# A change to a kernel

A Trainium2 kernel in Tile. Each change is traced through the code before it is run; then its result is given, and at the end why.

## The inputs

From the reference program:

~~~python
D_MODEL = 1024
BATCH = 1
SEQ = 1024
DEPTH = 1
SSM_GROUP = 16
SSM_GROUPS = D_MODEL // 32
SSM_WIDTH = SSM_GROUP * SSM_GROUPS
SSM_STATE = 64
DT_MIN = 1e-3
DT_MAX = 1e-1
FOX_HEAD_DIM = 64
FOX_HEADS = D_MODEL // 128
FOX_WIDTH = FOX_HEADS * FOX_HEAD_DIM
Q_BLOCK = 128
MEM_LEN = 256
MEM_HEADS = 4
MEM_HEAD_DIM = 128
MEM_WIDTH = MEM_HEADS * MEM_HEAD_DIM
FFN_HIDDEN = -(-8 * D_MODEL // (3 * 256)) * 256
N_BRANCHES = 2
RMS_EPS = 1e-6
SPLIT_Q = SSM_WIDTH
SPLIT_K = SPLIT_Q + FOX_WIDTH
SPLIT_V = SPLIT_K + FOX_WIDTH
SPLIT_F = SPLIT_V + FOX_WIDTH
SPLIT_G = SPLIT_F + FOX_HEADS
IN_WIDTH = SPLIT_G + N_BRANCHES * D_MODEL
kernel_name = "hybrid_s5_fox_gated_block"
~~~

The reference program's inputs, by name, type and shape:

~~~text
x: float32 [1, 1024, 1024]
mem: float32 [1, 256, 1024]
norm_mix: float32 [1, 1024]
w_in: float32 [1, 1024, 4104]
b_forget: float32 [1, 8]
lam_re: float32 [1, 32, 64]
lam_im: float32 [1, 32, 64]
log_dt: float32 [1, 32]
b_re: float32 [1, 32, 64, 16]
b_im: float32 [1, 32, 64, 16]
c_re: float32 [1, 32, 16, 64]
c_im: float32 [1, 32, 16, 64]
d_skip: float32 [1, 512]
w_glu: float32 [1, 512, 2048]
w_fox_o: float32 [1, 512, 1024]
w_mix_out: float32 [1, 1024, 1024]
norm_mem_q: float32 [1, 1024]
norm_mem_kv: float32 [1, 1024]
w_mem_q: float32 [1, 1024, 512]
w_mem_kv: float32 [1, 1024, 1024]
w_mem_o: float32 [1, 512, 1024]
norm_ffn: float32 [1, 1024]
w_ffn_in: float32 [1, 1024, 5632]
w_ffn_out: float32 [1, 2816, 1024]
norm_final: float32 [1024]
~~~

## The kernel

This version passes the check below. Parts that the changes do not touch are left out, as marked.

~~~python
from collections import namedtuple
from contextlib import ExitStack
import concourse.bass as bass
import concourse.tile as tile
from concourse import mybir
from concourse.masks import make_identity
from concourse._compat import with_exitstack
F32 = mybir.dt.float32
F32R = mybir.dt.float32r
I32 = mybir.dt.int32
BF16 = mybir.dt.bfloat16
AF = mybir.ActivationFunctionType
ALU = mybir.AluOpType
AX = mybir.AxisListType
PSUM = bass.MemoryType.PSUM
DRAM = bass.MemoryType.DRAM
P = 128
D = 1024
L = 1024
NT = 8
GRP = 32
NH = 8
DH = 64
ML = 256
MH = 4
FH = 2816
EPS = 1e-6
SLOT = 1040
WSLOT = 1088
NEG = -1.0e30
PSLOT = (0, 0, 1, 2, 3, 3, 4, 5, 5, 6, 7, 8, 9, 10, 10, 11)
# ... lines 32 to 38 stand in the diff
RSLOT_LATE = (0, 1, 2, 3, 4, 4, 5, 5, 6, 6, 7, 7)
ORDER_IN = """
Fm Fn G D0 D1 D2 F0 F1 D3 F2 F3 X24 Qm Qn R-1 Tm0 Tm1 Tm2 Tm3 Em0 Em1 W0 Em2 Em3 X6 W1 K0 D4 W2 K1 Q0 M D5 W3 j0 Q1 R0 k0 F4 K2 Q2 j1 W4 k1 S0v K3 F5 Q3 R1 j2 S1v W5 k2 V0 D6 j3 S2v k3 V1 S3v F6 | F7 D7 L T00 E00 T01 E01 T02 E02 T03 E03 W6 Q4 Q5 R2
T04 E04 T05 E05 V2 D8 T06 E06 T07 E07 W7 V3 S4v S5v W8 v D9 U00 Q6 Q7 R3 S6v S7v W9 Da u00
T10 E10 T11 E11 U10 Wa T12 E12 T13 E13 Db u10 T14 E14 U20 Wb T15 E15 T16 E16 T17 E17 u20 U30 P0 u30 P1 U01 P2 u01 U11 u11 P3 U21 P4 u21 U31 P5 u31
"""
EXTRA = (5, 8, 8, 10, 11, 11, 14, 15, 15, 17, 18, 18, 21, 22, 22, 24, 24, 25, 26, 27, 28, 29, 30, 31)
MAGIC = 12582912.0
RSQRT_BITS = 1597463007.0
INV_LN2 = 1.4426950408889634
LN2_HI = 0.693359375
LN2_LO = -2.12194440e-4
INV_2PI = 0.15915494309189535
TWO_PI_1 = 6.28125
TWO_PI_2 = 1.934051513671875e-3
TWO_PI_3 = 6.283185307179586 - TWO_PI_1 - TWO_PI_2
MULT = [*range(1, 9), *range(0, 128, 8), *range(0, 1024, 128)]
EXP_C = [1.0 / 5040, 1.0 / 720, 1.0 / 120, 1.0 / 24, 1.0 / 6, 0.5, 1.0]
SIN_C = [1.0 / 6227020800, -1.0 / 39916800, 1.0 / 362880, -1.0 / 5040, 1.0 / 120, -1.0 / 6]
COS_C = [1.0 / 479001600, -1.0 / 3628800, 1.0 / 40320, -1.0 / 720, 1.0 / 24, -0.5]
def f32(ap):
    return ap.bitcast(F32)
def by_step(row, h):
    return row.rearrange("p (t c) -> p t c", t=8)[:, :, 64 * h:64 * h + 64]
def columns_of(ps):
    return ps.rearrange("p (c t) -> p t c", t=8)
class Act:
    def __init__(self, pool, tag, bufs, nk, n, kg=2, name="a", lazy=False):
        self.kg, self.width = kg, D // kg
        def mk(s, k, h):
            return pool.tile([P, D], F32R, tag=tag, bufs=bufs, name=f"{name}{s}{k}_{h}") \
                .rearrange("p (k c) -> p k c", k=kg)
        def half(h):
            for k in range(nk // kg):
                for s, t in (("h", self.hi), ("l", self.lo)):
                    t[k][h] = mk(s, k, h)
        n_h = n // self.width
        self.hi, self.lo = [[[None] * n_h for _ in range(nk // kg)] for _ in range(2)]
        self.half = half
        if not lazy:
            for t, s in ((self.hi, "h"), (self.lo, "l")):
                for k in range(nk // kg):
                    for h in range(n_h):
                        t[k][h] = mk(s, k, h)
    def rhs(self, k, h):
        return tuple(t[k // self.kg][h][:, k % self.kg, :] for t in (self.hi, self.lo))
    def tok(self, k, t, nk=1):
        h, o = divmod(t * P, self.width)
        i = k % self.kg
        return tuple(a[k // self.kg][h][:, i:i + nk, o:o + P] if nk > 1 else a[k // self.kg][h][:, i, o:o + P]
                     for a in (self.hi, self.lo))
def weave(main, side, lead=0):
    n, m, done = len(main) - lead, len(side), 0
    for i, f in enumerate(main):
        f()
        want = m if i + 1 == len(main) else max(0, (i + 1 - lead) * m // max(n, 1))
        while done < want:
            side[done]()
            done += 1
class Shared:
    def __init__(self, pool):
        self.pool = pool
    def tmp(self, name, dt=F32):
        return self.pool.tile([P, D], dt, tag="tmp", bufs=6, name=name)
    def half(self, name, dt=F32):
        return self.pool.tile([P, 512], dt, tag="half", bufs=8, name=name)
class Block:
    BANKS = {"mm": 3, "sc": 2, "pv": 2, "misc": 1}
    def __init__(self, ctx, tc):
        self.tc, self.nc = tc, tc.nc
        nc = self.nc
        self.V, self.A, self.G, self.T, self.S = nc.vector, nc.scalar, nc.gpsimd, nc.tensor, nc.sync
        self.const = ctx.enter_context(tc.tile_pool(name="const", bufs=1))
        self.small = ctx.enter_context(tc.tile_pool(name="small", bufs=3))
        self.wpool = ctx.enter_context(tc.tile_pool(name="wpool", bufs=4))
        self.dram = ctx.enter_context(tc.tile_pool(name="dram", bufs=1, space=DRAM))
# ... lines 115 to 126 left out
    def wload(self, src, pool_lo=False):
# ... lines 128 to 132 left out
        self.split(hi[:, :cols], lo[:, :cols], raw[:, :cols], pool_lo)
# ... lines 134 to 137 left out
    def mm3(self, ps, lh, ll, rh, rl, first, last):
        T = self.T
        T.matmul(ps, lh, rh, start=first, stop=False)
# ... lines 141 to 146 left out
    def split(self, hi, lo, src, pool_lo=False):
        self.A.copy(hi, src)
        (self.G if pool_lo else self.V).tensor_sub(lo, src, f32(hi))
# ... lines 150 to 193 left out
    def turned(self, ps, b, act, t):
        for i in range(0, 4, act.kg):
            hi, lo = act.tok(4 * b + i, t, act.kg)
            self.split(hi, lo, ps[:, i * P:(i + act.kg) * P].rearrange("p (k c) -> p k c", k=act.kg))
# ... lines 198 to 245 left out
def hybrid_block_kernel(ctx: ExitStack, tc: tile.TileContext, x, mem, norm_in, w_u, w_qk, w_v, w_gate, b_forget,
# ... lines 247 to 264 left out
    big = ctx.enter_context(tc.tile_pool(name="big", bufs=16))
    uT = Act(big, "big", 16, 8, L, name="u")
    with tc.tile_pool(name="ssm", bufs=1) as sp:
        s5 = S5(B, sp, ssm_par)
        with tc.tile_pool(name="xin", bufs=1) as xp:
# ... lines 270 to 272 left out
    sh = Shared(ctx.enter_context(tc.tile_pool(name="sh", bufs=1, reuse_waits="tile")))
    glu = Glu(B, sh, big, yo_d, w_glu, gate_d)
    with tc.tile_pool(name="fox", bufs=1, reuse_waits="tile") as fp:
        Fox(B, fp, sh, uT, w_qk, w_v, b_forget[0], cum_d, rd_d, att_d).run(
            glu, mix_sums(B, sh, w_mix_out, ms_d), y_operands(B, lambda h: sh.tmp("fr") if h is not None else (
                sh.half("fh", F32R), sh.half("fl", F32R)), y_d, yo_d, 1))
    with tc.tile_pool(name="st2", bufs=1, reuse_waits="tile") as s2:
        stage_tail(B, big, s2, sh, xt, glu, att_d, gate_d, kv_d, w_fox_o, w_mix_out, ms_d, f_d, norm_mem_q, w_mem_q,
                   w_mem_o, norm_ffn[0], w_ffn_in, w_ffn_out, norm_final, out)
def stage_in(B, xp, s5, x, mem, norm_in, w_u, w_mem_kv, uT, u_d, kv_d):
# ... lines 283 to 285 left out
    tiles, ss, rs, raw, w, ps, us, kv = {}, {}, {}, {}, {}, {}, [], []
    names = {"m": -2, "n": -1, **{str(t): t for t in range(NT)}}
    gain = xp.tile([P, 16], F32, name="gain")
    def fetch(t):
        tiles[t] = xp.tile([P, D], F32, tag="xt", bufs=8, name="xt")
        S.dma_start(tiles[t], mem[(t + 2) * P:(t + 3) * P, :] if t < 0 else x[t * P:(t + 1) * P, :])
# ... lines 292 to 313 left out
    def evac(h, k):
        b, low = ps.pop(("t", h, k)), []
        for i in range(1 if h >= 0 else 2):
# ... lines 317 to 320 left out
            low.append((lo, src, g, hi))
# ... lines 322 to 335 left out
    def wsplit(i, pool):
        hl = [B.wpool.tile([P, WSLOT], F32R, tag=t_, name=t_)[:, :D] for t_ in ("whi", "wlo")]
        B.split(*hl, raw.pop(i), pool)
# ... lines 339 to 351 left out
    def keys_out(h):
# ... lines 353 to 355 left out
        B.split(kv[0][:, cs], kv[1][:, cs], ps.pop(("kt", h)))
# ... lines 357 to 378 left out
    def ssm_out(q, h):
        if h == 0:
            us.append(xp.tile([P, D], F32, tag="kv", bufs=4, name="us"))
# ... lines 382 to 386 left out
    half = lambda a: (-1 if a[0] == "m" else int(a[0]), int(a[1]))
    acts = {"F": lambda a: fetch(names[a]), "G": lambda a: S.dma_start(gain, norm_in), "Q": lambda a: square(names[a]),
# ... lines 389 to 393 left out
            "u": lambda a: ssm_out(int(a[0]), int(a[1])), "L": lambda a: s5.load(),
            "P": lambda a: next(prep, None), "X": lambda a: B.warm(int(a))}
    def take(steps):
        for step in steps.split():
            acts[step[0]](step[1:])
    first, rest = ORDER_IN.split("|")
    A.activation(junk[:, 0:2], B.mhalf, AF.Square)
    with B.tc.manual_schedule():
        take(first)
    B.tc.no_sync_barrier()
    take(rest)
def ffn_operands(B, pool, w_ffn_in, f_d, j):
    V, S = B.V, B.S
    r = {}
    def fetch():
        for i in range(2):
            r[i] = pool.tile([P, D], F32, name=f"fr{i}")
            S.dma_start(r[i], w_ffn_in[j, i])
    def put(n, src):
        st = pool.tile([P, D], F32R, tag="fst", bufs=2, name="fst")
        B.split(st[:, :512], st[:, 512:], src)
# ... lines 415 to 420 left out
    return [fetch] + [lambda n=n: step(n) for n in (1, 2, 3, 5, 6, 4, 7)]
def y_operands(B, mk, y_d, yo_d, p):
    V, S = B.V, B.S
    r = {}
    def fetch():
        for h in range(2):
            r[h] = mk(h)
            for q in range(2):
                S.dma_start(r[h][:, 512 * q:512 * q + 512].rearrange("p (t c) -> p t c", t=4),
                            y_d[2 * p + q, 4 * h:4 * h + 4].rearrange("t m g c -> (m g) t c"))
    def put(n, src):
        st = mk(None)
        B.split(st[0], st[1], src)
# ... lines 434 to 449 left out
    return [fetch] + [lambda n=n: step(n) for n in (1, 2, 4, 5, 7, 6, 3)]
# ... lines 451 to 488 left out
def mix_sums(B, sh, w_mix_out, ms_d):
    w = {}
    def fetch(p):
        w[p] = sh.tmp("wm1"), sh.tmp("wm2")
        for i in range(2):
            B.S.dma_start(w[p][i], w_mix_out[2 * p + i])
    def sums(p, part):
        w1, w2 = w[p]
        b11, b12, b21, b22 = w1[:, :512], w1[:, 512:], w2[:, :512], w2[:, 512:]
        for n, o, i in ((5, b11, b12), (7, b12, b22), (6, b22, b11), (4, b21, b22))[2 * part:2 * part + 2]:
            B.V.tensor_add(o, o, i)
            B.S.dma_start(ms_d[n, p // 2][:, 512 * (p % 2):512 * (p % 2) + 512], o)
    return [[lambda p=p: fetch(p) for p in range(4)], [lambda p=p, i=i: sums(p, i) for p in range(4) for i in range(2)]]
def stage_tail(B, big, s2, sh, x, glu, att_d, gate_d, kv_d, w_fox_o, w_mix_out, ms_d, f_d, g_cols, w_mem_q, w_mem_o, g_ffn,
# ... lines 503 to 507 left out
    def slot(dt=F32, name="t"):
        return s2.tile([P, D], dt, tag="t", bufs=NS2, name=name)
    tmp = sh.tmp
    def load(src, name):
        t_ = sh.half(name)
        S.dma_start(t_, src)
        return t_
# ... lines 515 to 518 left out
        for h in range(2):
            for i, dst in enumerate(aT.rhs(k, h)):
                S.dma_start(f32(dst), att_d[i, k * P:(k + 1) * P, 512 * h:512 * h + 512])
    def fox_fetch(p):
        fraw[p] = slot(name="fr") if p < 2 else B.wpool.tile([P, SLOT], F32, tag="raw", bufs=2, name="raw")[:, :D]
        S.dma_start(fraw[p], w_fox_o[p])
    def fox_split(p):
        pair = [bslot(F32R, "wf") for _ in range(2)] if p < 3 else \
            [B.wpool.tile([P, WSLOT], F32R, tag=tag, name=tag)[:, :D] for tag in ("whi", "wlo")]
        B.split(*pair, fraw.pop(p))
        fox[p] = [t_.rearrange("p (k c) -> p k c", k=4) for t_ in pair]
    def fox_gates(j):
        gbs[j] = [load(gate_d[D + j * P:D + (j + 1) * P, 512 * h:512 * h + 512], "gb") for h in range(2)]
    def fox_half(j, h):
        fh, fl = fox[j // 2]
        o = (j % 2) * P
        if h == 0:
            sgs[j] = glu.out.pop(j)
        po = B.bank(("misc", "sc")[h])
        B.gemm_t(po, fh[:, :, o:o + P], fl[:, :, o:o + P], aT, h, 4)
        gb = gbs[j][h]
        V.tensor_mul(gb, gb, po)
        V.tensor_add(sgs[j][:, 512 * h:512 * h + 512], sgs[j][:, 512 * h:512 * h + 512], gb)
    def operands(p):
        e, o = sgs.pop(2 * p), sgs.pop(2 * p + 1)
        a11, a21, a12, a22 = e[:, 512:], e[:, :512], o[:, 512:], o[:, :512]
        m7 = []
        def add(n):
            if n == 7:
                m7.append(sh.half("m7"))
                V.tensor_sub(m7[0], a11, a21)
            elif n == 5:
                V.tensor_sub(a21, a22, a21)
            elif n == 6:
                V.scalar_tensor_tensor(out=a11, in0=a21, scalar=-1.0, in1=a11, op0=ALU.mult, op1=ALU.subtract)
            elif n == 3:
                V.scalar_tensor_tensor(out=a12, in0=a11, scalar=-1.0, in1=a12, op0=ALU.mult, op1=ALU.subtract)
        def op(n, after):
            if after:
                add(after)
            src = m7.pop() if n == 7 else {1: a11, 2: a12, 5: a21, 6: a11, 3: a12, 4: a22}[n]
            late = p == 1 or p == 2 and n not in (3, 4)
            t_ = (bslot if late else slot)(F32R, "mo")
            ops[n, p] = t_[:, :512], t_[:, 512:]
            B.split(*ops[n, p], src)
        chain = (1, 2, 7, 5, 6, 3, 4)
        ahead = {1: 7, 2: 5, 5: 6, 6: 3}
        return [(i, p, lambda n=n: op(n, ahead.get(n))) for i, n in enumerate(chain)]
    def drain(n):
        for f in todo[:n]:
            f[2]()
        del todo[:n]
    steps = {j: glu.steps(j) for j in range(4, 8)}
    steps[3] = glu.tail
    wm = {}
    def mix_weights(n):
        for q in range(2):
            raw = B.wpool.tile([P, SLOT], F32, tag="raw", bufs=2, name="raw")[:, :D]
            if n > 3:
                S.dma_start(raw, ms_d[n, q])
            else:
                for i in range(2):
                    S.dma_start(raw[:, 512 * i:512 * i + 512],
                                w_mix_out[2 * (2 * q + i) + (n > 1)][:, 512 * (n > 2):512 * (n > 2) + 512])
            hl = [B.wpool.tile([P, WSLOT], F32R, tag=t_, name=t_)[:, :D] for t_ in ("whi", "wlo")]
            B.split(*hl, raw)
            for i in range(2):
                wm[n, 2 * q + i] = [t_[:, 512 * i:512 * i + 512] for t_ in hl]
    def fox_whole(j, n):
        for h in range(2):
            fox_half(j, h)
            drain(n)
    def products():
        fox_fetch(0)
        for j in range(3, 8):
            p6, p7, p5, p3, p4 = steps[j][-5:]
# ... lines 595 to 611 stand in the diff
            if j < 7:
                for f in steps[j + 1][:2]:
                    f()
            drain(1)
# ... lines 616 to 626 stand in the diff
            if j == 3:
                glu.gates(1)
            if j < 7:
                glu.gates(j + 1)
            drain(2)
            if j == 3:
                fox_split(0)
            glu.gate(j)
            if j == 3:
                att_load(2)
                for h in range(2):
                    glu.gate_value(1, h)
                glu.gate(1)
            if j == 4:
                fox_whole(0, 0)
                fox_gates(1)
                fox_whole(1, 0)
                todo.extend(operands(0))
                fox_fetch(1)
                fox_split(1)
            elif j > 4:
                fox_whole(j - 3, 1)
                if j == 6:
                    fox_fetch(2)
                    fox_split(2)
        glu.gated(7)
        todo.extend(operands(1))
        fox_fetch(3)
        fox_split(3)
        fox_gates(5)
        for j in range(5, 8):
            fox_whole(j, 1)
            if j < 7:
                fox_gates(j + 1)
            if j == 5:
                mix_weights(1)
            if j % 2:
                todo.extend(operands(j // 2))
                todo.sort(key=lambda f: f[:2])
    glu.spare = lambda: slot(name="sg")
    with B.tc.manual_schedule():
        products()
    B.tc.no_sync_barrier()
    MORDER = (1, 2, 6, 7, 5, 4, 3)
    H = {}
    u2 = Act(s2, "t", NS2, 8, L, name="u2", lazy=True)
    msets = [[B.bank(t_) for t_ in tags] for tags in (("mm", "mm", "mm", "sc"), ("misc", "pv", "pv", "sc"))]
    def residual(t):
        H[t] = bslot(name=f"h{t}")
        S.dma_start(H[t], x[t])
    def mix(n, p, i):
        hi, lo = ops[n, p]
        wh, wl = wm[n, p]
        ps = msets[n in (2, 7, 4)][i]
        gi = slice(i * P, (i + 1) * P)
        for k, (l_, r_) in enumerate(((hi, wh), (hi, wl), (lo, wh))):
            T.matmul(ps, l_[:, gi], r_, start=(n < 3 or n == 7) and p == 0 and k == 0, stop=p == 3 and k == 2,
                     skip_group_check=True)
    def mix_add(n, i):
        t, c, op = {1: (4, 0, ALU.add), 2: (4, 0, ALU.add), 6: (0, 0, ALU.add), 7: (0, 1, ALU.subtract),
                    5: (0, 1, ALU.subtract), 4: (0, 0, ALU.add), 3: (4, 1, ALU.subtract)}[n]
        h = H[t + i][:, 512 * c:512 * c + 512]
        V.tensor_tensor(out=h, in0=h, in1=msets[n in (2, 7, 4)][i], op=op)
    xss = {}
    gcol = s2.tile([P, 8], F32, name="gcol")
    S.dma_start(gcol, g_cols)
    def norm_rows(t):
        xs = xss[t] = bslot(name="xs")
        V.tensor_scalar(out=xs, in0=H[t], scalar1=B.rstd(H[t]), scalar2=None, op0=ALU.mult)
    def norm_cols(half, k):
        ps = B.bank(("misc", "pv", "pv")[k % 3])
        for i in range(4):
            T.transpose(ps[:, i * P:(i + 1) * P], xss[4 * half + i][:, k * P:(k + 1) * P], ident)
        g = gcol[:, k:k + 1]
        hi, lo = u2.rhs(k, half)
        A.activation(hi, ps, AF.Copy, scale=g)
# ... lines 703 to 733 left out
    def mem_q(h, hf):
        ps = B.bank()
        B.gemm_t(ps, *wq[h], u2, hf, 8)
        B.split(*qT.rhs(h, hf), ps)
# ... lines 738 to 769 left out
    def mem_turn(hf, b, tt):
# ... lines 771 to 776 left out
        for i in range(2):
            hi, lo = [p_.rearrange("p (k c) -> p k c", k=2)[:, :, tt * P:(tt + 1) * P] for p_ in pts[b][i]]
            B.split(hi, lo, pt[:, 2 * i * P:2 * (i + 1) * P].rearrange("p (k c) -> p k c", k=2))
    def mem_values(hf, b):
# ... lines 781 to 783 left out
        for i in range(2):
# ... lines 785 to 789 left out
            B.split(oh[b][:, i * 512:(i + 1) * 512], ol[b][:, i * 512:(i + 1) * 512], ps)
# ... lines 791 to 802 left out
    for i in range(len(steps) + 2):
        fs = cross[i > 9]
        if i < len(steps):
            fs.append(lambda s=steps[i]: mem_scores(*s))
        if i > 1:
            fs.append(lambda s=steps[i - 2]: mem_turn(*s))
            if steps[i - 2][2] == 3:
                fs.append(lambda s=steps[i - 2]: mem_values(*s[:2]))
# ... lines 811 to 822 left out
    def put(name, mk, i, src, neg=False):
        hi_, lo_ = blocks(name, mk)
        for kk in range(2):
# ... lines 826 to 830 left out
            else:
                B.split(hi, lo, sv)
# ... lines 833 to 877 left out
    def w_first(j):
        ra, rb = raws[j]
        a_ = wpair()
        B.split(*a_, ra)
        wts[j, 1], wts[j, 2] = [[t_[:, o:o + 512] for t_ in a_] for o in (0, 512)]
    def w_sums(j):
# ... lines 884 to 891 left out
        B.split(*wts[j, 5], ra[:, :512])
        V.tensor_add(ra[:, 512:], ra[:, 512:], ra[:, :512])
        V.tensor_add(ra[:, :512], ra[:, :512], b22)
        B.split(*wts[j, 6], ra[:, :512])
        B.split(*wts[j, 7], rb[:, :512])
    def w_last(j):
# ... lines 898 to 900 left out
        B.split(*wts[j, 3], rb[:, 512:])
        B.split(*wts[j, 4], ra[:, 512:])
    def prod(j, n, ps, first):
        wh, wl = [t_.rearrange("p (k c) -> p k c", k=4) for t_ in wts.pop((j, n))]
        hi, lo = comb[(None, "A11", "A12", "S4", "A22", "S1", "S2", "S3")[n]]
        for k in range(4):
            rh, rl = hi[k // 2][:, k % 2, :], lo[k // 2][:, k % 2, :]
            for i, (l_, r_) in enumerate(((wh, rh), (wh, rl), (wl, rh))):
                T.matmul(ps, l_[:, k, :], r_, start=first and k == 0 and i == 0, stop=k == 3 and i == 2,
# ... lines 910 to 1020 left out
    def o_get(m):
# ... lines 1022 to 1031 left out
        B.split(*hl, r_)
# ... lines 1033 to 1066 left out
    gfin = B.bcast_gain(s2, g_fin)
    sets.append([B.bank(t_) for t_ in ("mm", "mm", "pv", "pv")])
    for m, (n, p) in enumerate(seq):
        if n == 3 and p >= NP - LAST:
            break
        for i in range(4 if m else 0):
            o_mm(m, i)
        if m + AHEAD < len(seq):
            o_get(m + AHEAD)
        if n < 3 and p in (2, 4, 6, 8):
            t = 4 * (n - 1) + p // 2 - 1
            Hf[t] = slot(name="hf")
            S.dma_start(Hf[t], h_d[t])
        if p == NP - 1:
            for i in range(4):
                o_add(n, i)
                if n in (2, 5):
                    square(i if n == 2 else 4 + i, n // 3)
                if n == 4:
                    square(4 + i, 0)
                    finish(4 + i)
    h0, h1 = slice(0, 512), slice(512, D)
    rs, hg = {}, {}
    for i in range(2):
        raw = B.wpool.tile([P, SLOT], F32, tag="raw", bufs=2, name="hg")
        hg[2 * i], hg[2 * i + 1] = raw[:, h0], raw[:, h1]
    def gained(t, out_, cs):
        V.tensor_mul(out_, Hf[t][:, cs], gfin[:, cs])
    def scaled(t, on, cs):
        src = Hf[t][:, cs] if cs is h0 else hg[t]
        if on is A:
            A.activation(Hf[t][:, cs], src, AF.Copy, scale=rs[t])
        else:
            V.tensor_scalar(out=Hf[t][:, cs], in0=src, scalar1=rs[t], scalar2=None, op0=ALU.mult)
    def store(t, cs, q=S):
        q.dma_start(out[t][:, cs], Hf[t][:, cs])
    def added(i):
        for m in range(len(seq) - LAST, len(seq)):
            o_mm(m, i)
        o_add(3, i)
        square(i, 1)
        if i < 3:
            rs[i] = B.rsqrt(ssq[:, 2 * i:2 * i + 2], parts=2)
    for i in range(4):
        gained(i, Hf[i][:, h0], h0)
    part = small.tile([P, 1], F32, name="part", bufs=1)
    V.tensor_scalar(out=part, in0=ssq[:, 6:7], scalar1=EPS, scalar2=None, op0=ALU.add)
    with B.tc.manual_schedule():
        added(0)
        gained(0, hg[0], h1)
        added(1)
        gained(1, hg[1], h1)
        scaled(0, A, h0)
        added(2)
        gained(2, hg[2], h1)
        scaled(0, V, h1)
        store(0, slice(0, D))
        scaled(1, A, h0)
        added(3)
        scaled(1, V, h1)
        store(1, slice(0, D))
        gained(3, hg[3], h1)
        scaled(2, A, h0)
        scaled(2, A, h1)
        store(2, slice(0, D))
        rs[3] = B.rsqrt_dve(part, ssq[:, 7:8])
        scaled(3, V, h1)
        store(3, h1)
        scaled(3, A, h0)
        store(3, h0, A)
class Glu:
    def __init__(self, B, sh, big, yo_d, w_glu, gate_d):
        self.B, self.sh, self.big, self.yo_d, self.w_glu, self.gate_d = B, sh, big, yo_d, w_glu, gate_d
        self.y, self.w, self.raw, self.ev, self.out, self.val, self.ga = {}, {}, {}, {}, {}, {}, {}
    def load_y(self, n):
        for p in range(2):
# ... lines 1143 to 1150 stand in the diff
        self.B.S.dma_start(self.raw[j], self.w_glu[j])
    def gates(self, j):
        self.ga[j] = [self.sh.half("ga") for _ in range(2)]
        for h, ga in enumerate(self.ga[j]):
            self.B.S.dma_start(ga, self.gate_d[j * P:(j + 1) * P, 512 * h:512 * h + 512])
    def split(self, j, names, pool_lo=False):
        pair = [self.B.wpool.tile([P, WSLOT], F32R, tag=t, name=t)[:, :D] for t in ("whi", "wlo")]
        self.B.split(*pair, self.raw[j], pool_lo)
        for i, n in enumerate(names):
            self.w[j, n] = [t[:, 256 * i:256 * i + 256].rearrange("p (k c) -> p k c", k=2) for t in pair]
    def sums(self, j):
        G = self.B.G
        b11, b21, b12, b22 = [self.raw[j][:, 256 * i:256 * i + 256] for i in range(4)]
        for d, a in ((b21, b22), (b11, b12), (b12, b22), (b21, b11), (b22, b11)):
            G.tensor_add(d, d, a)
    def rest(self, j):
        self.split(j, (5, 4, 7, 6), POOL_LO)
        del self.raw[j]
    def prod(self, j, n, ps, first):
        wh, wl = self.w.pop((j, n))
        for k in range(2):
            hi, lo = self.y[n, k]
            for i, (l_, r_) in enumerate(((wh, hi), (wh, lo), (wl, hi))):
                self.B.T.matmul(ps, l_[:, k, :], r_, start=first and k == 0 and i == 0, stop=k == 1 and i == 2,
                                skip_group_check=True)
    def steps(self, j):
        B, ev = self.B, self.ev
        early = j < 2
        def p1():
            ev[j, 1] = B.bank("mm")
            self.out[j] = self.spare() if j == 6 else self.sh.tmp("sg")
            self.prod(j, 1, ev[j, 1], True)
            B.A.copy(self.out[j][:, :512], ev[j, 1])
        def p2():
            b2 = B.bank("mm" if j < 3 else "sc")
            self.prod(j, 2, b2, True)
            B.V.tensor_add(self.out[j][:, :512], self.out[j][:, :512], b2)
        def p6():
            self.prod(j, 6, ev[j, 1], False)
            B.A.copy(self.out[j][:, 512:], ev[j, 1])
        def p7():
            ev[j, 3] = B.bank("mm" if early else "pv")
            self.prod(j, 7, ev[j, 3], True)
        def p5():
            if early:
                t = self.sh.tmp("gv")
                self.val[j] = t[:, :512], t[:, 512:]
            else:
                self.val[j] = [self.sh.half("gv") for _ in range(2)]
            v = self.val[j][1]
            self.prod(j, 5, ev[j, 1], False)
            B.A.copy(v, ev[j, 1])
            B.V.scalar_tensor_tensor(out=v, in0=v, scalar=-1.0, in1=ev[j, 3], op0=ALU.mult, op1=ALU.subtract)
        def p3():
            self.prod(j, 3, ev[j, 1], False)
            self.mark = B.A.activation(self.val[j][0], ev.pop((j, 1)), AF.Copy, scale=-1.0).ins
        def p4():
            self.prod(j, 4, ev[j, 3], False)
            B.V.tensor_add(self.out[j][:, 512:], self.out[j][:, 512:], ev.pop((j, 3)))
        return [p1, p2, p6, p7, p5, p3, p4]
    def block(self, j, side):
        p6, p7, p5, p3, p4 = self.tail[-5:]
# ... lines 1213 to 1233 stand in the diff
        self.gate(j)
        side[2]()
    def gate_value(self, j, h):
        v = self.val[j][h]
        self.B.G.tensor_mul(v, v, self.ga[j][h])
    def gate(self, j):
        self.B.A.activation(self.out[j], self.out[j], AF.Sigmoid)
    def gated(self, j):
        for h, v in enumerate(self.val.pop(j)):
            cs = slice(512 * h, 512 * h + 512)
            self.B.V.tensor_mul(self.out[j][:, cs], self.out[j][:, cs], v)
class S5:
    def __init__(self, B, sp, par):
        self.B, self.sp, self.raw = B, sp, par
    def load(self):
        raw = self.sp.tile([P, 1584 + len(MULT)], F32, name="par")
        self.B.S.dma_start(raw, self.raw)
        v3 = lambda o: raw[:, o:o + 256].rearrange("p (j n) -> p j n", j=16)
        self.par = raw[:, 0:48]
        self.cT, self.braw = [v3(48), v3(304)], [v3(560), v3(816)]
        self.dm = raw[:, 1072:1584].rearrange("p (g m) -> p g m", g=GRP)
        self.mult = raw[:, 1584:]
    def prepare(self, xp):
        B, sp, cT, bb, par = self.B, self.sp, self.cT, self.braw, self.par
        V, A, G = B.V, B.A, B.G
        lr, li, ld = par[:, 0:16], par[:, 16:32], par[:, 32:48]
        def pt(name, shape, dt=F32):
            return sp.tile([P] + shape, dt, name=name)
        p_, s_ = B.exp_parts(lambda s: pt(f"edt_{s}", [16]), ld)
        dt = pt("dt", [16])
        V.scalar_tensor_tensor(out=dt, in0=p_, scalar=1.0, in1=s_, op0=ALU.add, op1=ALU.mult)
        th, a = pt("th", [16]), pt("a_re", [16])
        V.tensor_mul(a, lr, dt)
        V.tensor_mul(th, li, dt)
        nm = len(MULT)
        ka, mt = pt("ka", [16, 8]), pt("mt", [16, nm])
        for t_, v, n in ((ka, a, 8), (mt, th, nm)):
            V.tensor_tensor(out=t_, in0=v.unsqueeze(2).to_broadcast([P, 16, n]),
                            in1=self.mult[:, :n].unsqueeze(1).to_broadcast([P, 16, n]), op=ALU.mult)
        p_, s_ = B.exp_parts(lambda s: pt(f"ela_{s}", [128]), ka.rearrange("p j k -> p (j k)"))
        R = pt("R", [16, 8])
        V.scalar_tensor_tensor(out=R.rearrange("p j k -> p (j k)"), in0=p_, scalar=1.0, in1=s_, op0=ALU.add, op1=ALU.mult)
        p1, s1 = [t_.rearrange("p (j k) -> p j k", j=16)[:, :, 0] for t_ in (p_, s_)]
        em = pt("em", [16])
        V.scalar_tensor_tensor(out=em, in0=s1, scalar=-1.0, in1=s1, op0=ALU.add, op1=ALU.bypass)
        e2 = pt("e2", [16])
        V.tensor_mul(e2, p1, s1)
        V.tensor_add(em, em, e2)
        yield
        sn, cs, sh = [t_.rearrange("p (j k) -> p j k", j=16)
                      for t_ in B.sincos(sp, xp, mt.rearrange("p j k -> p (j k)"), 16 * nm, "trg")]
        yield
        self.sn, self.cs = sn, cs
        self.r8 = R[:, :, 7]
        self.la = [pt("la_re", [16, 8]), pt("la_im", [16, 8])]
        self.ld = [pt("ld_re", [16, 8]), pt("ld_im", [16, 8])]
        for t_, tr in zip(self.la, (cs, sn)):
            V.tensor_mul(t_, R, tr[:, :, 0:8])
        for t_, s2 in zip(self.ld, self.la):
            for i in range(7):
                V.tensor_copy(t_[:, :, i], s2[:, :, 6 - i])
        yield
        xr, yi, t1, den = pt("xr", [16]), pt("yi", [16]), pt("t1", [16]), pt("den", [16])
        V.tensor_mul(xr, em, cs[:, :, 0])
        V.tensor_mul(t1, sh[:, :, 0], sh[:, :, 0])
        V.scalar_tensor_tensor(out=xr, in0=t1, scalar=-2.0, in1=xr, op0=ALU.mult, op1=ALU.add)
        V.tensor_copy(yi, self.la[1][:, :, 0])
        V.tensor_mul(den, lr, lr)
        V.tensor_mul(t1, li, li)
        V.tensor_add(den, den, t1)
        V.reciprocal(den, den)
        qr, qi = pt("qr", [16]), pt("qi", [16])
        V.tensor_mul(qr, xr, lr)
        V.tensor_mul(t1, yi, li)
        V.tensor_add(qr, qr, t1)
        V.tensor_mul(qr, qr, den)
# ... lines 1310 to 1329 left out
    def t2(self, name, bufs=1):
        return self.qp.tile([P, 512], F32, tag=f"q_{name}", bufs=bufs, name=name)
    def slot(self, name, bufs=1):
# ... lines 1333 to 1345 left out
        for o, (bx, by), op in ((0, (0, 1), ALU.subtract), (1, (1, 0), ALU.add)):
# ... lines 1347 to 1456 left out
Projection = namedtuple("Projection", "load parts evac")
class Fox:
    def __init__(self, B, fp, sh, uT, w_qk, w_v, b_forget, cum_d, rd_d, att_d):
        self.B, self.fp, self.sh, self.uT, self.w_qk, self.w_v, self.b_forget = B, fp, sh, uT, w_qk, w_v, b_forget
        self.cum_d, self.rd_d, self.att_d = cum_d, rd_d, att_d
    def values_of_v(self, fetches, sums, y_ops):
# ... lines 1463 to 1476 left out
        for b, (c0, n) in ((1, (256, 264)), (0, (0, 256))):
            for t in range(NT):
# ... lines 1479 to 1494 left out
                if i in (1, 2, 3, 4, 10, 12, 13, 14):
                    if i < 8:
                        sums.pop(0)()
                    else:
                        with B.tc.issue_after(self.logged):
                            sums.pop(0)()
# ... lines 1501 to 1504 left out
    def log_forget(self):
# ... lines 1506 to 1514 left out
        pp, sc = B.exp_parts(lambda s: tmp[5 + "xc k r p ib".split().index(s)], ax)
# ... lines 1516 to 1564 left out
    def project(self, h):
# ... lines 1566 to 1568 left out
        def load():
            raw = B.wpool.tile([P, SLOT], F32, tag="raw", bufs=2, name="raw")[:, :D]
            S.dma_start(raw, self.w_qk[h])
            wh = B.wpool.tile([P, WSLOT], F32R, tag="whi", name="whi")[:, :D]
            wl = B.wpool.tile([P, WSLOT], F32R, tag="wlo", name="wlo")[:, :D]
            B.split(wh, wl, raw)
            self.pj[h] = [t.rearrange("p (k c) -> p k c", k=8) for t in (wh, wl)]
# ... lines 1576 to 1593 left out
        return Projection(load, [lambda hf=hf, k=k: part(hf, k) for hf in range(2) for k in range(8)],
# ... lines 1595 to 1621 left out
    def scores(self, h, qc, kt):
# ... lines 1623 to 1643 left out
        self.hi_todo.append((h, qc, kt, off, ph, pl))
    def values_hi(self):
        u = h, qc, kt, off, ph, pl = self.hi_todo.pop(0)
        self.lo_todo.append(u)
# ... lines 1648 to 1651 left out
        ps = self.pvs[h, qc]
        va, vl = self.vh[kt // 2][:, kt % 2, h, :], self.vl[kt // 2][:, kt % 2, h * DH:(h + 1) * DH]
        self.B.T.matmul(ps[0:65, off:], va, ph[:, off:], start=kt == 0, stop=False)
        self.B.T.matmul(ps[0:64, off:], vl, ph[:, off:], start=False, stop=False)
    def values_lo(self):
        h, qc, kt, off, ph, pl = self.lo_todo.pop(0)
        ps = self.pvs[h, qc]
        last = kt == 4 * qc + 3
        self.B.T.matmul(ps[0:65, off:], self.vh[kt // 2][:, kt % 2, h, :], pl[:, off:], start=False, stop=last)
        if last:
            self.B.A.copy(by_step(self.num[h], qc), columns_of(ps[0:65, :]))
            if qc == 1:
                self.final = self.finish(h)
    def finish(self, h):
        B, S = self.B, self.B.S
        num = self.num.pop(h)
        rc = B.small.tile([P, NT], F32, name="rc")
        S.dma_start(rc, num[64:65, :].rearrange("o (p c) -> o p c", c=NT))
        rb = []
        def spread():
            B.V.reciprocal(rc, rc)
            S.dma_start(self.rd_d[h].rearrange("(p c) -> p c", c=NT), rc)
            rb.append(self.fp.tile([64, L], F32, tag="rb", bufs=2, name="rb"))
            self.spread[h] = S.dma_start(rb[0], self.rd_d[h].partition_broadcast(64)).ins
        def quotient():
            B.V.tensor_mul(num[0:64, :], num[0:64, :], rb[0])
        def parts():
            hi = self.fp.tile([64, L], F32R, tag="rb", bufs=2, name="ahi")
            lo = self.fp.tile([64, L], F32R, tag="rb", bufs=2, name="alo")
            B.split(hi, lo, num[0:64, :])
            for i, a in enumerate((hi, lo)):
                S.dma_start(self.att_d[i, h * DH:(h + 1) * DH, :], f32(a))
        if h == NH - 1:
            return spread, quotient, parts
        spread()
        quotient()
        parts()
    def run(self, glu, extra, y_ops):
        B, fp, S = self.B, self.fp, self.B.S
        self.values_of_v(*extra, y_ops)
        self.setup()
        def load_y(n):
            with B.tc.issue_after(self.spread[NH - 4]):
                glu.load_y(n)
        g0, g1, g2 = [glu.steps(j) for j in range(3)]
        glu.tail = g2
        filler = g0[:5] + g1[:2] + g0[5:] + g1[2:5] + g2[:2] + g1[5:]
        pro = [self.project(h) for h in range(NH)]
        for h in range(3):
            pro[h].load()
        for f in pro[0].parts[:8] + pro[0].evac[:1] + pro[0].parts[8:] + pro[0].evac[1:]:
            f()
        for f in pro[1].parts[:8] + pro[1].evac[:1]:
            f()
        weave(pro[1].parts[8:], self.row_max(0))
        self.max_row(0)
        pro[1].evac[1]()
        units = [(qc, kt) for qc in range(2) for kt in range(4 * qc + 4)]
        for h in range(NH):
            side = {i: [] for i in range(12)}
            late = h == NH - 2
            if late:
                for i, f in enumerate(pro[h + 1].parts[8:]):
                    side[i // 2].append(f)
                side[3].append(pro[h + 1].evac[1])
            if h + 1 < NH:
                for i, f in enumerate(self.row_max(h + 1)):
                    side[(RSLOT_LATE if late else RSLOT)[i]].append(f)
                side[9].append(lambda: self.max_row(h + 1))
            if h + 2 < NH:
                n = 8 if h + 3 == NH else 16
                for i, f in enumerate(pro[h + 2].parts[:n]):
                    side[i if n == 8 else PSLOT[i]].append(f)
                side[9].append(pro[h + 2].evac[0])
                if n == 16:
# ... lines 1727 to 1742 stand in the diff
                self.scores(h, *u)
                for f in side[i]:
                    f()
                if len(self.hi_todo) > 2:
                    self.values_hi()
                if len(self.lo_todo) > 1:
                    self.values_lo()
        while self.hi_todo:
            self.values_hi()
        while self.lo_todo:
            self.values_lo()
        with B.tc.manual_schedule():
            glu.block(2, self.final)
        B.tc.no_sync_barrier()
def _laid_out(inputs):
    import numpy as np
    f = {k: np.ascontiguousarray(v) for k, v in inputs.items()}
    w_in = f["w_in"][0]
    def rows(w, nk):
        k, c = w.shape
        return w.reshape(k // (nk * P), nk, P, c).transpose(0, 2, 1, 3).reshape(k // (nk * P), P, nk * c)
    def columns(w, n):
        return np.stack([rows(w[:, i:i + n], w.shape[0] // P)[0] for i in range(0, w.shape[1], n)])
    q, k = w_in[:, 512:1024], w_in[:, 1024:1536]
    ffn, kv = f["w_ffn_in"][0], f["w_mem_kv"][0]
    glu = f["w_glu"][0].reshape(4, 8, 16, 2 * D).transpose(0, 2, 1, 3)[[0, 2, 1, 3]].reshape(512, 2 * D)
    pair = lambda a: a.reshape(16, 2 * 64).T
    state = lambda a: a.reshape(16, 2, 64, 16).transpose(1, 2, 0, 3).reshape(P, 256)
    skip = np.zeros((P, GRP, 16), np.float32)
    for m in range(16):
        skip[P - 16 + m, :, m] = f["d_skip"][0].reshape(GRP, 16)[:, m]
    par = np.concatenate([pair(f["lam_re"][0]), pair(f["lam_im"][0]), np.repeat(f["log_dt"][0].reshape(16, 2), 64, axis=1).T,
                          state(f["c_re"][0].transpose(0, 2, 1)), state(f["c_im"][0].transpose(0, 2, 1)),
                          state(f["b_re"][0]), state(f["b_im"][0]), skip.reshape(P, 512),
                          np.broadcast_to(np.array(MULT, np.float32), (P, len(MULT)))], axis=1)
    side = lambda a, b, n: np.concatenate([columns(a, n).reshape(-1, P, a.shape[0] // P, n),
                                           columns(b, n).reshape(-1, P, b.shape[0] // P, n)], axis=3)
    out = {
        "x": f["x"], "mem": f["mem"],
        "norm_in": np.concatenate([f[n][0].reshape(8, P).T for n in ("norm_mem_kv", "norm_mix")], axis=1),
        "w_u": columns(w_in[:, 0:512].reshape(D, 4, 8, 16).transpose(0, 1, 3, 2).reshape(D, 512), P),
        "w_qk": side(q, k, DH).reshape(NH, P, D),
        "w_v": rows(w_in[:, 1536:2056], 2),
        "w_gate": columns(w_in[:, 2056:], P),
        "b_forget": f["b_forget"], "ssm_par": par,
        "w_glu": np.concatenate([columns(glu[:, D:], P), columns(glu[:, :D], P)], axis=2),
        "w_fox_o": columns(f["w_fox_o"][0], 2 * P),
        "w_mix_out": rows(f["w_mix_out"][0], 1),
        "norm_mem_q": f["norm_mem_q"][0].reshape(8, P).T,
        "w_mem_q": columns(f["w_mem_q"][0], P),
        "w_mem_kv": np.concatenate([columns(kv[:, :512], P), rows(kv[:, 512:], 2)]),
        "w_mem_o": rows(f["w_mem_o"][0], 1),
        "norm_ffn": f["norm_ffn"],
        "w_ffn_in": np.stack([columns(ffn[:, :FH], P), columns(ffn[:, FH:], P)], axis=1),
        "w_ffn_out": f["w_ffn_out"], "norm_final": f["norm_final"],
    }
    return {n: np.ascontiguousarray(a) for n, a in out.items()}
_OUTS = [((1, 1024, 1024), "float32")]
def kernel(**inputs):
    import numpy as _np
    import concourse.bacc as _bacc
    import concourse.tile as _tile
    from concourse import mybir as _mybir
    from concourse.bass_utils import run_bass_kernel_spmd as _run
    nc = _bacc.Bacc("TRN2", target_bir_lowering=False, num_devices=1, dynamic_dma_scratch_size=1024)
    arrays, args = {}, []
    for name, a in _laid_out(inputs).items():
        arrays[f"in_{name}_dram"] = a
        args.append(nc.dram_tensor(f"in_{name}_dram", a.shape, _mybir.dt.from_np(a.dtype), kind="ExternalInput").ap())
    for i, (shape, dtype) in enumerate(_OUTS):
        dt = _mybir.dt.from_np(_np.dtype(dtype))
        args.append(nc.dram_tensor(f"out_{i}_dram", shape, dt, kind="ExternalOutput").ap())
    with _tile.TileContext(nc) as tc:
        hybrid_block_kernel(tc, *args)
    r = _run(nc, [arrays], core_ids=[0])
    got = tuple(r.results[0][f"out_{i}_dram"] for i in range(len(_OUTS)))
    return got[0]
~~~

## The check

Each version is built for the chip and then run in the instruction-level simulator with its race detector on. The run must end, and the outputs must be finite and agree with the reference within bounds. A version can fail by a data race, a semaphore race, a deadlock, NaN or inf, wrong values, a read of memory that it has not written, or a refusal by the build. The simulator fills memory that was never written with NaN and refuses most reads of bytes that still belong to an earlier tile. Tile gives a tile its slot at its first write; tiles of one tag take their slots in the order in which the code first writes them, while other ready work may be reordered; a deadlock over slots is found when the kernel is built.

## Change 1, to the kernel above

~~~diff
--- before.py
+++ after.py
@@ -32,7 +32,9 @@
 RSLOT = (0, 1, 2, 3, 4, 4, 5, 5, 6, 6, 7, 7)
 YLATE = ((0, 1), (1, 2), (3, 6), (5, 7), (8, 5), (10, 3))
 YLAST = ((0, 4),)
-GSLOT = (6, 0, 1, 3, 4, 6, 7, 8, 8, 10)
+GPLAN = ((6, 0, "fetch", 0), (6, 0, "fetch", 1), (6, 3, "first", 0), (6, 4, "sums", 0), (6, 10, "rest", 0), (7, 1, "first", 1),
+         (7, 2, "sums", 1), (7, 2, "fetch", 2), (7, 5, "rest", 1), (7, 5, "fetch", 3), (7, 6, "first", 2), (7, 7, "sums", 2),
+         (7, 10, "rest", 2), (7, 11, "first", 3), (7, 11, "sums", 3))
 GATE_POOL = True
 POOL_LO = False
 Y_AT = (0, 4, 5, 6, 8, 9, 11, 15)
@@ -595,17 +597,17 @@
             if j < 5:
                 att_load(3 * (j - 3))
             p6()
-            if j < 7:
-                glu.split(j + 1, (1, 2, None, 3))
             p7()
             p5()
+            if j < 7:
+                glu.rest(j + 1)
+            if j < 6:
+                glu.fetch(j + 2)
             if j == 4:
                 glu.gated(1)
             if j == 3:
                 glu.gated(0)
                 att_load(1)
-            if j < 7:
-                glu.sums(j + 1)
             if j == 3:
                 for h in range(2):
                     glu.gate_value(2, h)
@@ -616,11 +618,10 @@
             if j > 3:
                 fox_gates(max(0, j - 3) if j > 4 else 0)
             p3()
-            if j < 7:
-                glu.rest(j + 1)
-            if j < 5:
-                glu.fetch(j + 3)
             p4()
+            if j < 6:
+                glu.first(j + 2)
+                glu.sums(j + 2)
             glu.gated(j - 1)
             glu.gate_value(j, 1)
             glu.gate_value(j, 0)
@@ -1143,8 +1144,7 @@
             t = self.big.tile([P, D], F32R, tag="big", name="yo")
             self.B.S.dma_start(f32(t), self.yo_d[p, n])
             self.y[n, p] = t[:, :512], t[:, 512:]
-    def load(self, j):
-        self.fetch(j)
+    def first(self, j):
         self.split(j, (1, 2, None, 3))
     def fetch(self, j):
         self.raw[j] = self.B.wpool.tile([P, SLOT], F32, tag="raw", bufs=2, name="raw")[:, :D]
@@ -1213,21 +1213,20 @@
         self.tail = self.steps(j + 1)
         p6()
         side[0]()
-        self.split(j + 1, (1, 2, None, 3))
         p7()
+        p5()
+        self.rest(j + 1)
         self.fetch(j + 2)
-        p5()
         self.gates(0)
-        self.sums(j + 1)
         for f in self.tail[:2]:
             f()
-        self.rest(j + 1)
-        self.fetch(j + 3)
         p3()
         for h in range(2):
             self.gate_value(0, h)
         self.gates(j)
         p4()
+        self.first(j + 2)
+        self.sums(j + 2)
         side[1]()
         self.gate(0)
         self.gates(j + 1)
@@ -1727,16 +1726,14 @@
                     side[11].append(pro[h + 2].evac[1])
             if h + 3 < NH:
                 side[5].append(pro[h + 3].load)
+            for i, f, j in [g[1:] for g in GPLAN if g[0] == h]:
+                side[i].append(lambda f=f, j=j: getattr(glu, f)(j))
             if late:
                 for i, n in YLATE:
                     side[i].append(lambda n=n: load_y(n))
-                side[GSLOT[0]].append(lambda: glu.load(0))
             if h == NH - 1:
                 for i, n in YLAST:
                     side[i].append(lambda n=n: load_y(n))
-                for i, f in zip(GSLOT[1:], (lambda: glu.sums(0), lambda: glu.rest(0), lambda: glu.load(1), lambda: glu.sums(1),
-                                            lambda: glu.rest(1), lambda: glu.load(2), lambda: glu.sums(2), lambda: glu.fetch(3), lambda: glu.rest(2))):
-                    side[i].append(f)
                 for i, f in enumerate(filler):
                     side[i * 12 // len(filler)].append(f)
             for i, u in enumerate(units):
~~~

### Trace

1. The diff, hunk by hunk.
   - Constants: `GSLOT` goes and `GPLAN` arrives, 15 entries of (head, step, method, product set).
   - `products()`: `rest(j + 1)` and `fetch(j + 2)` now follow `p5()`, while `first(j + 2)` and `sums(j + 2)` follow `p4()`. The old split, sums, rest and `fetch(j + 3)` calls are removed. Tags touched: `raw` (2 slots), `whi`/`wlo` (4 each).
   - `Glu`: `load` becomes `first`, without its fetch.
   - `block`: the same regrouping with j = 2.
   - `Fox.run`: `GPLAN` entries are appended to `side`, and the old appends go. `filler`, `YLATE` and `YLAST` stay.

2. Names. `getattr(glu, f)(j)` needs `fetch`, `first`, `sums` and `rest`, and all four exist on `Glu`. The lambda binds `f=f, j=j`, so later rebinding does no harm. The printed uses of `glu.load` and `GSLOT` are all replaced, and the other `.load` calls belong to `Projection` or `S5`. The comprehension variable `g` is local to the list and does not disturb `g0`, `g1`, `g2`.

3. Order within a step. `GPLAN` entries are appended before the filler. With 16 functions, `side[i * 12 // 16]` in head 7 places:
   - set 0: p1, p2 at step 0, p6 at 1, p7 at 2, p5 at 3, p3 at 5, p4 at 6;
   - set 1: p1 at 3, p2 at 4, p6 at 6, p7 at 7, p5 at 8, p3 at 10, p4 at 11;
   - set 2: p1 and p2 at 9.

4. Is every weight written before its product asks for it? `first(0)` is at (6,3) and `rest(0)` at (6,10), both before head 7. `first(1)` at (7,1) precedes step 3. `rest(1)` at (7,5) precedes p6 at step 6. `first(2)` at (7,6) precedes step 9. `rest(2)` at (7,10) precedes `block`, where p6, p7, p5, p4 of set 2 run. `first(3)` at (7,11) precedes `self.tail[:2]` in `block`. `rest(3)` in `block` precedes p6 of set 3 at j = 3. `first(4)` at the end of `block` precedes `steps[4][:2]`. No `self.w.pop` finds a missing key here.

5. Main loop. At j = 3: `rest(4)`, `fetch(5)`, `first(5)`, `sums(5)`. At j = 5: `rest(6)`, `fetch(7)`, `first(7)`, `sums(7)`. At j = 6 only `rest(7)` runs, and at j = 7 none. `steps[j + 1][:2]` needs `first(j + 1)`, issued one trip earlier; p6, p7, p5 of j need `rest(j)`, issued in trip j - 1. The last trip has both halves of set 7.

6. In-place sums: could `sums` alter `raw` before names 1, 2, 3 are split, or `rest` read half-made sums? Every listing goes first, sums, rest for each set, even (7,11), where first 3 stands before sums 3. `G.tensor_add(d, d, a)` overwrites bytes that ACT and DVE read, and it reads no bytes before the DMA wrote them. Those are tile accesses, so the cross-engine waits are generated. The operands stay SBUF fp32, legal on GpSimd, which the Trainium skill's PSUM page bars only from PSUM.

7. `raw` slots, two, call them A and B. The last projection load is `pro[7].load` at head 4 step 5, so head 6 starts with both splits already issued.
   - fetch 0 takes A and fetch 1 takes B at (6,0).
   - fetch 2 at (7,2) takes A, last read by `rest(0)` at (6,10).
   - fetch 3 at (7,5) takes B, last read by `rest(1)`, listed just before it.
   - fetch 4 in `block` takes A after `rest(2)` at (7,10); fetch 5 at j = 3 takes B after `rest(3)`.
   - fetch 6 takes A after `rest(4)`; fetch 7 takes B after `rest(5)`.
   - `fox_fetch(2)` at j = 6 takes A after `rest(6)` at j = 5, and `fox_fetch(3)` takes B after `rest(7)`.

   Each release is earlier in the code than its claimant.

8. `whi`/`wlo`, four slots. The first-write order is first 0, rest 0, first 1, rest 1, first 2 and so on, the same sequence as the old one. Here the tiles are also released in that order, so a fifth tile waits for the tile four places back.
   - first 2 at (7,6) needs first 0, last read by p3 of set 0 at step 5.
   - rest 2 at (7,10) needs rest 0, last read by p4 at step 6.
   - first 3 at (7,11) needs first 1, last read by p3 of set 1 at step 10.
   - rest 3 in `block` needs rest 1, last read by p4 of set 1 at step 11.
   - first 4 needs first 2, whose p3 is already issued in `block`.
   - rest 4 at j = 3 needs rest 2, whose p4 was in `block`.
   - first 5 after p4 needs first 3, whose p3 just preceded it.
   - `fox_split(3)` needs first 6, whose p3 was at j = 6.

   The first four take the places of projections 4 to 7. Projection 7's last parts are at head 6 step 3, long before rest 1 claims that place. No tile waits on a reader that comes later in the code.

9. Does a fixed engine order in `manual_schedule` close a cycle? In `block` the PE order p6, p7, p5, tail p1, p2, p3, p4 is unchanged, and so are the bank claims. ACT now takes p5's copy, rest 3's copy, p1's copy, p3's copy, first 4's copy. rest 3 waits on `sums(3)`, issued before `block`; first 4 waits on fetch 4 and on p3, both earlier. `sums(4)` on GpSimd follows `gate_value(0, h)`, whose `ga` load and p5 value are earlier.

10. At j = 3 the sync queue carries `att_load(0)` ahead of fetch 5, and DVE's part of `first(5)` then depends on that fetch. Could `att_load(0)` wait on later DVE work? Its source, the rows of heads 0 and 1 in `att_d`, is written by `parts()` in the head loop of `Fox.run`, before this trip. The allocation of `aT` stands in omitted lines, so its slot origin is not confirmed; the printed lines show no later producer it would need. `gate_value(2, h)` stays ahead of `sums(5)` on GpSimd, so `gated(2)` is not trapped behind it.

11. `half` tiles: `gates(0)` still follows p5's `gv` allocation in `block`, and `gates(1)` and `gates(j + 1)` keep their places, so first-write order in that tag is unchanged. PSUM tags are untouched. Tile sizes are equal, so space does not grow. The arithmetic per set is identical, so values should hold.

12. Weighing: no fault found. The riskiest new access is `first(2)` reclaiming the `whi`/`wlo` pair of `first(0)` at (7,6), closed by p3 of set 0 at step 5; next is fetch 3, closed by `rest(1)` just ahead of it. What remains open is the omitted `aT` allocation. The forecast is a pass.

Verdict before the run: it passes the check (chance of passing: 88 in 100).

### Result

The version deadlocked.

~~~text
DeadlockException: Deadlock detected!
Tile gv_6187 (needed by I-6235, InstActivation from kernel.py::1206) is waiting for a slot of tag 'half' of pool 'sh' (bufs=8); all of that tag's slots are held by ga_6098, ga_6099, gb_6225, gb_6227, gv_6032, gv_6033, gv_6188, m7_6220.
If the tiles on a line above must be live at the same time, raise bufs= for their tag or give some of them another tag.
  line 1812, in kernel: with _tile.TileContext(nc) as tc:
~~~

## Trying a fix

The message stops p3's `A.activation` into `gv_6187`, `val[5][0]`. Its eight holders are `val[4]` (`gv_6032`, `gv_6033`), `ga_6098` and `ga_6099` of `gates(5)`, `gv_6188` from p5, `m7_6220` from `drain(1)`, and `gb_6225`, `gb_6227` of `fox_gates(2)`. `gate_value(5, 1)` on GpSimd could free `ga_6099`, and `gated(4)` on DVE `val[4]`. The change put `first(7)` and `sums(7)` ahead of both. The ACT copies of `first(7)` stand behind the blocked p3; its DVE subtraction needs them, and the in-place `sums(7)` must wait for its reads of `raw`. Under `manual_schedule` both queues stop, closing the cycle. A repair must put a releasing call ahead of these waits. Moving the pair below `gated` and both `gate_value` calls frees both queues without another slot; `block` already has `gate_value(0, h)` first.

~~~diff
--- before.py
+++ after.py
@@ -620,10 +620,10 @@
             p3()
             p4()
+            glu.gated(j - 1)
+            glu.gate_value(j, 1)
+            glu.gate_value(j, 0)
             if j < 6:
                 glu.first(j + 2)
                 glu.sums(j + 2)
-            glu.gated(j - 1)
-            glu.gate_value(j, 1)
-            glu.gate_value(j, 0)
             if j == 3:
                 glu.gates(1)
~~~

At j = 5, `gate_value(5, 1)` needs only p5's result and the loaded gate, so it frees `ga_6099` without p3; `gated(4)` can also free two slots. ACT order, tile first-write order and tile counts do not change. `sums(j + 2)` now follows `gate_value(j, 0)`, which needs p3 of the same trip, while `rest(j + 2)` comes one trip later. The remaining risk is a later cycle in the trips or left-out slots that this deadlock hid. Chance of passing: 88 in 100.

The patched version passed the check.

The run confirms that moving the pair cures the fault for the check; the patched version was not run on a chip. It does not show whether `gate_value` or `gated` alone would suffice. `first(7)` makes one ACT copy, not several. "A repair must put a releasing call ahead of these waits" is too strong: `p3()` above `fox_gates` would lower the live count instead. The change's grouping stays; the sums give up starting ahead of the gate products.

## Why change 1 failed

A tile's first write needs a free slot, and under `manual_schedule` each engine keeps its listed order, so when every slot is held, at least one release must not queue behind work that needs that write. The limit of eight comes from `bufs=8`. The original reached the same eight live tiles at p3. Its `rest(j + 1)` already held DVE behind p3, but its GpSimd `sums(j + 1)` stood before p3, so `gate_value(j, 1)` stayed free to release a slot.

On a chip. The build stops while the instructions are being ordered, so no program exists and nothing reaches a chip.

The trace in hindsight. Step 12 is the false step: "no fault found", with only the `aT` allocation left open. It rests on step 11, whose words hold but do not settle the tag: "`half` tiles: `gates(0)` still follows p5's `gv` allocation in `block` ... so first-write order in that tag is unchanged." An unchanged order of first writes was taken as enough, and neither the live tiles nor the place of their releases was checked.

Step 10 tested GpSimd order only at j = 3, for `gate_value(2, h)`. It missed that `gate_value(j, 1)` now follows `sums(j + 2)` for j = 3 to 5. Step 9 looked for a cycle between engines only in `block`, although `products()` also runs under `manual_schedule`.

Steps 7 and 8 count releases for `raw` and `whi`/`wlo`; that exercise was never done for `half`.

To carry over. When work is moved inside a fixed-order section, count the live tiles of every tag at each first write, including tags whose allocations did not move. Where the new tile makes more than the slots hold, check that some release can run on its own engine without waiting for, or queuing behind, work that needs the blocked instruction.
